# A change to a kernel

A Trainium2 kernel in Tile. Each change is traced through the code before it is run; then its result is given, and at the end why.

## The inputs

From the reference program:

~~~python
D_MODEL = 1024
BATCH = 1
SEQ = 1024
DEPTH = 1
MIX_WIDTH = D_MODEL
POOL_WIDTH = MIX_WIDTH // 2
POOL_WINDOWS = (2, 4, 8, 16)
N_POOL_GROUPS = len(POOL_WINDOWS)
POOL_GROUP_DIM = POOL_WIDTH // N_POOL_GROUPS
RET_WIDTH = MIX_WIDTH - POOL_WIDTH
RET_HEADS = 4
RET_HEAD_DIM = RET_WIDTH // RET_HEADS
RET_CHUNK = 128
ROPE_BASE = 10000.0
IN_WIDTH = POOL_WIDTH + 4 * RET_WIDTH
D_FF = 2816
EPS = 1e-6
kernel_name = "macaron_pool_retention_hybrid"
_drawn_inputs = setup_inputs
def setup_inputs(seed: int = 0) -> dict:
    key = jax.random.key(seed)
    ks = jax.random.split(key, 20)
    f32 = jnp.float32
    def nrm(k, shape, fan_in):
        return jax.random.normal(k, shape, f32) * (fan_in ** -0.5)
    def gain(k, shape):
        return 1.0 + 0.05 * jax.random.normal(k, shape, f32)
    L = DEPTH
    return {
        "x": jax.random.normal(ks[0], (BATCH, SEQ, D_MODEL), f32),
        "ffn1_norm": gain(ks[1], (L, D_MODEL)),
        "ffn1_w1": nrm(ks[2], (L, D_MODEL, D_FF), D_MODEL),
        "ffn1_w3": nrm(ks[3], (L, D_MODEL, D_FF), D_MODEL),
        "ffn1_w2": nrm(ks[4], (L, D_FF, D_MODEL), D_FF),
        "mix_norm": gain(ks[5], (L, D_MODEL)),
        "w_in": nrm(ks[6], (L, D_MODEL, IN_WIDTH), D_MODEL),
        "pool_w": nrm(ks[7], (L, N_POOL_GROUPS, POOL_GROUP_DIM, POOL_GROUP_DIM), POOL_GROUP_DIM),
        "pool_scale": gain(ks[8], (L, POOL_WIDTH)),
        "ret_norm": gain(ks[9], (L, RET_WIDTH)),
        "w_out": nrm(ks[10], (L, MIX_WIDTH, D_MODEL), MIX_WIDTH),
        "ffn2_norm": gain(ks[11], (L, D_MODEL)),
        "ffn2_w1": nrm(ks[12], (L, D_MODEL, D_FF), D_MODEL),
        "ffn2_w3": nrm(ks[13], (L, D_MODEL, D_FF), D_MODEL),
        "ffn2_w2": nrm(ks[14], (L, D_FF, D_MODEL), D_FF),
        "final_norm": gain(ks[15], (D_MODEL,)),
    }
def setup_inputs(seed=0):
    import zlib
    import numpy as np
    out = dict(_drawn_inputs(seed))
    spreads = {}
    factors = {'ret_norm': 3.411, 'ffn2_norm': 3.474}
    for name, (base, spread) in spreads.items():
        noise = np.random.default_rng([zlib.crc32(name.encode()), seed]).standard_normal(out[name].shape)
        drawn = base * np.exp(spread * noise) if base else spread * noise
        out[name] = __import__('jax').numpy.asarray(drawn.astype(out[name].dtype))
    for name, factor in factors.items():
        out[name] = (out[name] * factor).astype(out[name].dtype)
    return out
~~~

## The kernel

This version passes the check below.

~~~python
from collections import deque
from contextlib import ExitStack
from itertools import chain
import concourse.bass as bass
import concourse.tile as tile
from concourse import mybir
from concourse._compat import with_exitstack
F32 = mybir.dt.float32
F32R = mybir.dt.float32r
AF = mybir.ActivationFunctionType
ALU = mybir.AluOpType
PSUM = bass.MemoryType.PSUM
DRAM = bass.MemoryType.DRAM
P = 128
T = 1024
D = 1024
FF = 2816
NK = D // P
NF = FF // P
NP = NF // 2
HT = 512
EPS = 1e-6
HEADS = 4
WINDOWS = (2, 4, 8, 16)
U = 512
PAD = 16
SPARE = 32
LEAD = 4
AHEAD = 3
N_PLAIN = 3
STEPS = (
    ("11", "11", 0, True),
    ("12", "21", 1, True),
    ("s2", "t2", 0, False),
    ("s1", "t1", 2, True),
    ("s3", "t3", 0, False),
    ("s4", "22", 2, False),
    ("22", "t4", 0, False),
)
TS = {"t2": 0, "t1": 1, "t4": 2, "t3": 3}
GS = {"t3": 0, "t1": 1, "t4": 2, "t2": 3}
BLOCKS = {"11": 0, "12": 1, "21": 2, "22": 3}
@with_exitstack
def block(ctx, tc, a):
    nc = tc.nc
    const = ctx.enter_context(tc.tile_pool(name="const", bufs=1))
    edge = ctx.enter_context(tc.tile_pool(name="edge", bufs=1, side="right"))
    nc.vector.memset(edge.tile([P, 248], F32, name="edge")[:, :1], 0.0)
    rp = ctx.enter_context(tc.tile_pool(name="rp", bufs=1))
    wp = ctx.enter_context(tc.tile_pool(name="wp", bufs=3))
    tp = ctx.enter_context(tc.tile_pool(name="tp", bufs=1))
    pp = ctx.enter_context(tc.tile_pool(name="pp", bufs=8, space=PSUM))
    dp = ctx.enter_context(tc.tile_pool(name="dp", bufs=1, space=DRAM))
    ones = const.tile([P, P], F32R, name="ones")
    raw = wp.tile([P, U], F32, name="raw", tag="raw")
    nc.vector.memset(raw[:, :P], 1.0)
    nc.scalar.copy(ones, raw[:, :P])
    cols = const.tile([P, 40], F32, name="cols")
    g_ffn1, g_mix, g_ffn2, g_fin = (cols[:, 8 * i:8 * i + 8] for i in range(4))
    g_ret, s_pool = cols[:, 32:36], cols[:, 36:40]
    invc = const.tile([P, 16], F32, name="invc")
    rcol = const.tile([P, NK], F32, name="rcol")
    nc.vector.memset(const.tile([P, SPARE], F32, name="spare")[:, :1], 0.0)
    def ps(n=HT):
        t = pp.tile([P, HT], F32, name="ps", tag="ps")
        return t[:, :n]
    def split(src, hi, lo):
        nc.scalar.copy(hi, src)
        nc.vector.tensor_tensor(out=lo, in0=src, in1=hi.bitcast(F32), op=ALU.subtract)
    def sub(out, x, y):
        nc.vector.tensor_tensor(out=out, in0=x, in1=y, op=ALU.subtract)
    early = {}
    def fetch(*key, into=None):
        if key not in early:
            raw = wp.tile([P, U], F32, name="raw", tag="raw")
            nc.sync.dma_start(out=raw, in_=a[key[0]][key[1:]])
            early[key] = into or tuple(wp.tile([P, U], F32R, name="w" + p, tag="w" + p) for p in "hl")
            split(raw, *early[key])
    def unit(*key, then=None):
        fetch(*key)
        if then:
            fetch(*then)
        return early.pop(key)
    def mm3(out, l, r, start, stop, chained=False):
        (lh, ll), (rh, rl) = l, r
        nc.tensor.matmul(out, lh, rh, start=start, stop=False, skip_group_check=chained)
        nc.tensor.matmul(out, ll, rh, start=False, stop=False, skip_group_check=chained)
        nc.tensor.matmul(out, lh, rl, start=False, stop=stop, skip_group_check=chained)
    def cut(pair, *idx):
        return tuple(x[idx] for x in pair)
    def blk(pair, i):
        return cut(pair, slice(None), slice(i * P, i * P + P))
    def halves(n=2):
        return [slice(i * T // n, (i + 1) * T // n) for i in range(n)]
    HV = halves()
    temps = [None]
    def short(tag, w, dt=F32):
        return temps[0](tag, dt)[:, :w]
    def rstd(r, n):
        w = r.shape[-1]
        hi, lo = short("n0", w, F32R), short("n1", w, F32R)
        split(r, hi, lo)
        yield
        o = ps(w)
        nc.tensor.matmul(o, ones, hi, start=True, stop=False)
        nc.tensor.matmul(o, ones, lo, start=False, stop=True)
        yield from root(o, r, n)
    def root(o, r, n):
        w = r.shape[-1]
        v = short("n2", w)
        nc.vector.tensor_scalar(out=v, in0=o, scalar1=1.0 / n, scalar2=EPS, op0=ALU.mult, op1=ALU.add)
        yield
        nc.scalar.activation(r, v, AF.Abs_reciprocal_sqrt)
        yield
        s = short("rs", w)
        nc.vector.tensor_tensor(out=s, in0=r, in1=r, op=ALU.mult)
        nc.vector.tensor_tensor(out=s, in0=s, in1=v, op=ALU.mult)
        nc.vector.tensor_scalar(out=s, in0=s, scalar1=-0.5, scalar2=1.5, op0=ALU.mult, op1=ALU.add)
        nc.vector.tensor_tensor(out=r, in0=r, in1=s, op=ALU.mult)
    class Norm:
        def __init__(self, sq):
            self.r = rp.tile([P, T], F32, name="r", tag="r")
            self.sq, self.n = sq, 0
        def add(self, x, sl, first, eng=None):
            w = sl.stop - sl.start
            if first:
                nc.scalar.activation(self.r[:, sl], x, AF.Square)
                return
            self.n += 1
            sq = self.sq(self.n)[:, :w]
            nc.scalar.activation(sq, x, AF.Square)
            (eng or nc.vector).tensor_tensor(out=self.r[:, sl], in0=self.r[:, sl], in1=sq, op=ALU.add)
        def finish(self, sl):
            for _ in rstd(self.r[:, sl], D):
                pass
        def last(self, x, sl, n):
            first = not hasattr(self, "o")
            if first:
                self.o = ps(sl.stop - sl.start)
                nc.tensor.matmul(self.o, ones.bitcast(F32), self.r[:, sl], start=True, stop=False)
            self.n += 1
            sq = self.sq(self.n)[:, :sl.stop - sl.start]
            nc.scalar.activation(sq, x, AF.Square)
            if not first:
                nc.tensor.matmul(self.o, ones.bitcast(F32), self.prev, start=False, stop=False)
            self.prev = sq
            if n == 0:
                nc.tensor.matmul(self.o, ones.bitcast(F32), sq, start=False, stop=True)
                for _ in root(self.o, self.r[:, sl], D):
                    pass
    def scale_split(x, gain, hi, lo):
        nc.scalar.activation(hi, x, AF.Copy, scale=gain)
        nc.vector.scalar_tensor_tensor(
            out=lo, in0=x, scalar=gain, in1=hi.bitcast(F32), op0=ALU.mult, op1=ALU.subtract
        )
    class Weights:
        def __init__(self, sets, into):
            self.into, self.pools = into, None
            self.units, self.tiles = [], []
            for n, (src, names) in enumerate(sets):
                at = len(self.units)
                if names is SEVEN:
                    src, i = src
                    for b, need in (("21", 0), ("11", 0), ("12", 1), ("22", 0)):
                        self.tiles.append(((n, b), at + need, a[src][i, BLOCKS[b]]))
                    self.units += [(n, name, False) for name in SEVEN]
                else:
                    for k, (i, b) in enumerate(names):
                        self.tiles.append(((n, i, b), at + k, a[src][i, BLOCKS[b]]))
                        self.units.append((n, (i, b), n == len(sets) - 1))
            self.last_at = at
            self.raw, self.ready, self.at, self.loaded = {}, {}, 0, 0
            self.n_raw = self.n_slot = 0
        def load(self, upto):
            while self.loaded < len(self.tiles) and self.tiles[self.loaded][1] <= upto:
                key, _, part = self.tiles[self.loaded]
                pool = wp if self.pools is None or self.n_raw % 5 < 3 else self.pools
                self.n_raw += self.pools is not None
                t = self.raw[key] = pool.tile([P, U], F32, name="raw", tag="raw")
                nc.sync.dma_start(out=t, in_=part)
                self.loaded += 1
        def slot(self, kept):
            if kept and self.into and self.at - self.last_at >= 4:
                return self.into(self.at - self.last_at - 4)
            pool = wp if self.pools is None or self.n_slot % 5 < 3 else self.pools
            self.n_slot += 1
            return tuple(pool.tile([P, U], F32R, name="w" + p, tag="w" + p) for p in "hl")
        def make(self):
            n, name, kept = self.units[self.at]
            self.load(self.at + AHEAD)
            key = (n, *name) if isinstance(name, tuple) else (n, name)
            split(self.raw[(n, "s2") if name == "s4" else key], *(pair := self.slot(kept)))
            self.ready[self.at] = pair
            if name in ("11", "12", "s2", "s1"):
                out, x, y = {"11": ("s1", "21", "22"), "12": ("s2", "s1", "11"), "s2": ("s3", "11", "21"),
                             "s1": ("s2", "s2", "12")}[name]
                if name != "s1":
                    self.raw[n, out] = self.pools.tile([P, U], F32, name="S", tag="S")
                nc.vector.tensor_tensor(out=self.raw[n, out], in0=self.raw[n, x], in1=self.raw[n, y], op=ALU.add)
            self.at += 1
        def upto(self, i):
            while self.at <= min(i, len(self.units) - 1):
                self.make()
    PLAIN4 = ("11", "21", "12", "22")
    INNER4 = ("11", "12", "21", "22")
    SEVEN = tuple(s[0] for s in STEPS)
    class Ffn:
        def __init__(self, name, fl, gain, last, into=None):
            self.fl, self.gain = fl, gain
            seq = [("up", i) for i in range(3)]
            for i in range(NP - 2):
                seq += [("down", i), ("up", 2 * i + 3), ("up", 2 * i + 4)]
            self.seq = seq + [("up", NF - 1)]
            sets = []
            for kind, i in self.seq:
                if kind == "up":
                    sets.append((name + "_w13", [(i, b) for b in PLAIN4]) if i < N_PLAIN else ((name + "_w13", i), SEVEN))
                else:
                    sets.append(((name + "_w2s", i), SEVEN))
            sets.append((name + "_w2c", [(i, INNER4[s]) for s, i in last]))
            self.w = Weights(sets, into)
            self.p, self.tt, self.todo, self.held, self.i = {}, {}, deque(), [], 0
        def ctile(self):
            return self.fl.tile([P, 3, HT], F32, name="c", tag="c")
        def otile(self, name="o", dt=F32):
            return self.fl.tile([P, 2, HT], dt, name=name, tag="o", bufs=6)
        def plain(self):
            for c in ("11", "21", "22"):
                self.p[c] = self.fl.tile([P, 2, 4, HT], F32R, name="p" + c, tag="p" + c)
            self.p["12"] = self.fl.tile([P, 2, 4, HT], F32R, name="p12", tag="gt")
        def part(self, c, j):
            if c in TS:
                return self.tt[j][:, 0, TS[c]], self.tt[j][:, 1, TS[c]]
            return self.p[c][:, 0, j], self.p[c][:, 1, j]
        def temps(self):
            f = {}
            def get(tag, dt):
                which = int(tag in ("n0", "n1"))
                if which not in f:
                    f[which] = self.otile("n", (F32, F32R)[which])
                return f[which][:, int(tag in ("n1", "rs"))]
            return get
        def signed(self, out, x, y):
            nc.vector.scalar_tensor_tensor(out=out, in0=x, scalar=-1.0, in1=y, op0=ALU.mult, op1=ALU.subtract)
        def scaled(self, j, load):
            x = self.xs[j] = []
            for dh in range(2):
                d = j + 4 * dh
                t = self.otile("xs")
                nc.scalar.activation(t, load(t, d), AF.Copy, scale=self.gain[:, d:d + 1])
                x.append(t)
        xs = {}
        def sums(self, j):
            x = self.xs[j]
            (x11, x12), (x21, x22) = ((t[:, 0], t[:, 1]) for t in x)
            sub(x22, x22, x12)
            sub(x12, x11, x12)
            self.signed(x11, x22, x11)
            self.signed(x21, x11, x21)
            g = self.tt[j] = tp.tile([P, 2, 4, HT], F32R, name=f"t{j}", tag=f"t{j}")
            for i, t in enumerate(x):
                split(t, g[:, 0, 2 * i:2 * i + 2], g[:, 1, 2 * i:2 * i + 2])
        def next(self, lead=LEAD):
            self.w.upto(self.i)
            pair = self.w.ready.pop(self.i)
            self.i += 1
            return pair
        def after(self, lead=LEAD, n=1):
            self.w.upto(self.i - 1 + lead)
            for _ in range(n + (len(self.todo) > 3)):
                if self.todo:
                    self.todo.popleft()()
        def up_plain(self, fb, r, feed=None, hooks={}):
            acc = {}
            for s, b in enumerate(PLAIN4):
                wu = self.next()
                w, kk = int(b[0]) - 1, int(b[1]) - 1
                if w not in acc:
                    acc[w] = [ps() for _ in HV]
                for k in range(4):
                    kb = 4 * kk + k
                    if feed:
                        feed(4 * s + k)
                    for h in range(2):
                        mm3(acc[w][h], blk(wu, k), self.part(f"{kk + 1}{h + 1}", k), kb == 0, kb == NK - 1)
                    if feed and s == 0 and k < 3:
                        self.w.upto(k + 1)
                if s in hooks:
                    hooks[s]()
                if not feed or s:
                    self.after(LEAD - (s < 2 if feed else 0))
            c, gq, at = self.ctile(), self.gq_of(fb), 2 * (fb % 2)
            def scaled(w):
                for h, sl in enumerate(HV):
                    nc.vector.tensor_tensor(out=gq[:, at + h] if w else c[:, h], in0=acc[w][h], in1=r[:, sl], op=ALU.mult)
            def mult():
                x = gq[:, at:at + 2]
                nc.vector.scalar_tensor_tensor(out=x, in0=x, scalar=-1.0, in1=c[:, 0:2], op0=ALU.mult, op1=ALU.mult)
            self.todo += [lambda: scaled(0), lambda: self.silu(c), lambda: scaled(1), mult]
            self.gated(fb)
        def silu(self, c):
            nc.scalar.activation(c[:, 0:2], c[:, 0:2], AF.Silu)
        def gq_of(self, fb):
            if fb % 2 == 0:
                self.gq = self.fl.tile([P, 4, HT], F32, name="gq", tag="gq")
            return self.gq
        def gated(self, fb):
            gq = self.gq
            n = fb // 2
            if n >= NP - 2:
                def room():
                    tag = ("gt", "p11")[n - NP + 2]
                    self.gl[n] = self.fl.tile([P, 2, 4, HT], F32R, name="gl", tag=tag)
                def two(at):
                    g = self.gl[n]
                    split(gq[:, at:at + 2], g[:, 0, at:at + 2], g[:, 1, at:at + 2])
                if fb % 2 == 0:
                    self.held = [lambda: (room(), two(0))]
                else:
                    self.todo.append(lambda: two(2))
                return
            def first():
                self.gt = self.fl.tile([P, 2, 4, HT], F32R, name="gt", tag="gt")
                self.gp = self.gpool.tile([P, 2, 3, HT], F32R, name="gp", tag="gp")
                split(gq[:, 0], self.gp[:, 0, 0], self.gp[:, 1, 0])
            def t1():
                sub(gq[:, 1], gq[:, 0], gq[:, 1])
                split(gq[:, 1], self.gt[:, 0, 1], self.gt[:, 1, 1])
            def second():
                split(gq[:, 2:4], self.gp[:, 0, 1:3], self.gp[:, 1, 1:3])
            def ts():
                self.signed(gq[:, 3], gq[:, 1], gq[:, 3])
                self.signed(gq[:, 0], gq[:, 3], gq[:, 0])
                self.signed(gq[:, 2], gq[:, 3], gq[:, 2])
            def whole():
                for i in (slice(2, 4), slice(0, 1)):
                    split(gq[:, i], self.gt[:, 0, i], self.gt[:, 1, i])
            if fb % 2 == 0:
                self.held = [first, t1]
            else:
                self.todo += [second, ts, whole]
        gl = {}
        def release(self):
            self.todo += self.held
            self.held = []
        def up(self, fb, r):
            banks, c, gq, at = {}, self.ctile(), self.gq_of(fb), 2 * (fb % 2)
            for name, part, b, opens in STEPS:
                wu = self.next()
                if opens:
                    banks[b] = ps()
                o = banks[b]
                for k in range(4):
                    mm3(o, blk(wu, k), self.part(part, k), opens and k == 0, k == 3, True)
                if name == "11":
                    nc.scalar.copy(c[:, 0], o)
                elif name == "12":
                    nc.vector.tensor_tensor(out=c[:, 0], in0=o, in1=c[:, 0], op=ALU.add)
                elif name == "s2":
                    nc.scalar.copy(c[:, 1], o)
                elif name == "s1":
                    nc.scalar.copy(c[:, 2], o)
                elif name == "s3":
                    nc.vector.tensor_tensor(out=c[:, 2], in0=o, in1=c[:, 2], op=ALU.add)
                    nc.vector.tensor_tensor(out=gq[:, at + 1], in0=c[:, 2], in1=r[:, HV[1]], op=ALU.mult)
                elif name == "s4":
                    nc.vector.tensor_tensor(out=c[:, 1], in0=o, in1=c[:, 1], op=ALU.add)
                    nc.vector.tensor_tensor(out=c[:, 0:2], in0=c[:, 0:2], in1=r.rearrange("p (h t) -> p h t", h=2), op=ALU.mult)
                    self.silu(c)
                else:
                    nc.vector.tensor_tensor(out=gq[:, at], in0=o, in1=r[:, HV[0]], op=ALU.mult)
                    x = gq[:, at:at + 2]
                    nc.vector.tensor_tensor(out=x, in0=x, in1=c[:, 0:2], op=ALU.mult)
                self.after()
            self.gated(fb)
        def down(self, accum=ALU.add):
            g, gp = self.gt, self.gp
            banks, out = {}, {}
            shares = {"11": ("11", True, False), "12": ("11", False, True), "s2": ("12", True, False),
                      "s1": ("22", True, False), "s3": ("22", False, True), "s4": ("12", False, True),
                      "22": ("21", True, True)}
            for name, part, b, opens in STEPS:
                wu = self.next()
                if opens:
                    banks[b] = [ps() for _ in range(4)]
                rhs = (g[:, 0, GS[part]], g[:, 1, GS[part]]) if part in GS else tuple(
                    gp[:, i, ("11", "21", "22").index(part)] for i in range(2))
                q, first, final = shares[name]
                half = -0.5 if q[0] == "1" else 0.5
                if first:
                    out[q] = [self.otile() for _ in range(2)]
                for j in range(4):
                    mm3(banks[b][j], blk(wu, j), rhs, opens, True, True)
                for j in range(4):
                    o, x = banks[b][j], out[q][j // 2][:, j % 2]
                    if first:
                        nc.scalar.activation(x, o, AF.Copy, scale=half)
                    else:
                        nc.vector.scalar_tensor_tensor(out=x, in0=o, scalar=half, in1=x, op0=ALU.mult, op1=ALU.add)
                    if final and j % 2:
                        to = hq[int(q[0]) - 1, int(q[1]) - 1, j - 1:j + 1].rearrange("j p t -> p j t")
                        nc.gpsimd.dma_start(out=to, in_=out[q][j // 2], accum_op=accum)
                self.after()
        def last(self, runs, fill, done):
            y = [self.fl.tile([P, 4, 2, HT], F32, name="y", tag=t) for t in ("p21", "p22")]
            for hs in ([slice(0, 2)] if len(runs) == 1 else [slice(0, 1), slice(1, 2)]):
                for d in range(0, NK, 4 // (2 * (hs.stop - hs.start))):
                    n = 4 // (2 * (hs.stop - hs.start))
                    for h in range(hs.start, hs.stop):
                        nc.sync.dma_start(
                            out=y[d // 4][:, d % 4:d % 4 + n, h], in_=hq[d // 4, h, d % 4:d % 4 + n].rearrange("j p t -> p j t")
                        )
            self.y = y
            y = [y[d // 4][:, d % 4].rearrange("p h t -> p (h t)") for d in range(NK)]
            while self.todo:
                self.todo.popleft()()
            acc, kept = {}, {}
            def share(ri, d, n):
                if (n, d // 2) not in kept:
                    kept[n, d // 2] = self.next()
                    self.w.upto(self.i + LEAD - 2)
                wu = kept[n, d // 2]
                if (ri, d) not in acc:
                    acc[ri, d] = [ps(sl.stop - sl.start) for sl in runs[ri]]
                g = self.gl[NP - 2 + n]
                for o, sl in zip(acc[ri, d], runs[ri]):
                    h, at = sl.start // HT, slice(sl.start % HT, sl.start % HT + sl.stop - sl.start)
                    for f in range(2):
                        mm3(o, blk(wu, 2 * (d % 2) + f), (g[:, 0, 2 * f + h, at], g[:, 1, 2 * f + h, at]), n == f == 0, n == f == 1)
            def finish(ri, d):
                share(ri, d, 1)
                for o, sl in zip(acc.pop((ri, d)), runs[ri]):
                    nc.vector.scalar_tensor_tensor(
                        out=y[d][:, sl], in0=o, scalar=-0.5, in1=y[d][:, sl], op0=ALU.mult, op1=ALU.add
                    )
                done(y, d, ri)
            items = [(ri, d) for ri in range(len(runs)) for d in range(NK)]
            for it in items[:fill]:
                share(*it, 0)
            for it in items[:fill]:
                finish(*it)
            for it in items[fill:]:
                share(*it, 0)
                finish(*it)
    def fl_pool(name):
        return tc.tile_pool(name=name, bufs=1, reuse_waits="tile")
    def wb_pool(name):
        return tc.tile_pool(name=name, bufs=2, reuse_waits="tile", side="right")
    class Extra:
        def __init__(self, pool):
            self.pool = pool
        def tile(self, shape, dt, name, tag):
            return self.pool.tile(shape, dt, name=name, tag=tag, bufs={"raw": 2, "S": 3}.get(tag, 2))
    hq = dp.tile([2, 2, 4, P, HT], F32, name="h_dram", tag="h_dram")
    flp = fl_pool("f1")
    fl = flp.__enter__()
    wbp = wb_pool("wb1")
    f1 = Ffn("f1", fl, g_ffn1, [(s, i) for s in range(4) for i in (NP - 2, NP - 1)])
    f1.w.pools = Extra(wbp.__enter__())
    gpp = fl_pool("gp1")
    f1.gpool = gpp.__enter__()
    nc.scalar.dma_start(out=cols, in_=a["cols"])
    nc.scalar.dma_start(out=invc, in_=a["invc"])
    f1.plain()
    temps[0] = f1.temps()
    sq1 = fl.tile([P, 2, T], F32, name="sq", tag="gq")
    n1 = Norm(lambda n: sq1[:, n % 2])
    xin = [tp.tile([P, 4, 2, HT], F32, name="x", tag=t) for t in ("t3", "t2")]
    xin = [xin[k // 4][:, k % 4] for k in range(NK)]
    def x_load(k):
        nc.sync.dma_start(out=xin[k], in_=a["x"][k // 4, :, k % 4].rearrange("h p t -> p h t"))
    nc.sync.dma_start(out=xin[0][:, 0], in_=a["x"][0, 0, 0])
    def feed1(step):
        if step == 0:
            return
        if step >= NK:
            n1.add(xin[step - NK].rearrange("p h t -> p (h t)"), slice(0, T), step == NK)
            return
        for n in {1: (3,), 2: (4, 5), 3: (6, 7)}.get(step, ()):
            x_load(n)
        x_split(step)
    def x_split(k):
        for h in range(2):
            scale_split(xin[k][:, h], g_ffn1[:, k:k + 1], *f1.part(f"{k // 4 + 1}{h + 1}", k % 4))
    def first_ups(f, r, feed, hooks):
        for fb in range(N_PLAIN):
            f.release()
            f.up_plain(fb, r, None if fb else feed, {s: h for s in range(4) if (h := hooks.get((fb, s)))})
    def finish_both(n, f):
        for sl in HV:
            temps[0] = f.temps()
            n.finish(sl)
    f1.w.upto(0)
    nc.sync.dma_start(out=xin[0][:, 1], in_=a["x"][0, 1, 0])
    x_load(1)
    x_load(2)
    x_split(0)
    def early_hooks(n, f, load):
        hooks = {(1, 0): lambda: finish_both(n, f)}
        for j, at in enumerate(((1, 2), (1, 3), (2, 0), (2, 1))):
            def hook(j=j):
                if j < 3:
                    f.scaled(j, load)
                if j == 2:
                    f.scaled(3, load)
                f.sums(j)
            hooks[at] = hook
        return hooks
    first_ups(f1, n1.r, feed1, early_hooks(n1, f1, lambda t, d: xin[d]))
    def body(f, r, base=None):
        for kind, i in f.seq[N_PLAIN:]:
            if kind == "up":
                f.release()
                f.up(i, r)
            elif i or base is None:
                f.down()
            else:
                f.down(ALU.bypass)
                for q in range(4):
                    nc.gpsimd.dma_start(out=hq[q // 2, q % 2], in_=base[q // 2, q % 2], accum_op=ALU.add, max_dma_last_dim=8192)
    body(f1, n1.r, a["x"])
    um, nm = [], [None]
    def done1(y, d, ri):
        if not um:
            for m in range(4):
                t = tp.tile([P, 2, 2, T], F32R, name=f"um{m}", tag=f"t{m}")
                um.extend((t[:, i, 0], t[:, i, 1]) for i in range(2))
            sq = fl.tile([P, 2, T], F32, name="sq", tag="gq")
            nm[0] = Norm(lambda n: sq[:, n % 2])
        nc.gpsimd.dma_start(out=hq[d // 4, :, d % 4].rearrange("h p t -> p h t"), in_=y[d].rearrange("p (h t) -> p h t", h=2))
        scale_split(y[d], g_mix[:, d:d + 1], um[d][0], um[d][1])
        nm[0].add(y[d], slice(0, T), d == 0)
        if d == 6:
            fetch("w_t", 3, 0)
    f1.release()
    f1.last([HV], 2, done1)
    gpp.__exit__(None, None, None)
    flp.__exit__(None, None, None)
    wbp.__exit__(None, None, None)
    u, r = um, nm[0].r
    cr = tc.tile_pool(name="cr", bufs=1, reuse_waits="tile", side="right")
    cpool = cr.__enter__()
    ma = tc.tile_pool(name="ma", bufs=1, reuse_waits="tile")
    pool = ma.__enter__()
    temps[0] = lambda tag, dt: pool.tile([P, HT], dt, name=tag, tag="t1" if tag == "rs" else tag, bufs=2 if tag == "rs" else 1)
    cat = [None] * 8
    cosr = pool.tile([P, T], F32, name="cosr")
    sinr = pool.tile([P, T], F32, name="sinr")
    r_dram = dp.tile([1, T], F32, name="r_dram", tag="r_dram")
    blks = [("w_t", b, kk) for b in (3, 2, 1, 0, 4, 8, 12, 5, 9, 13, 6, 10, 14, 7, 11, 15) for kk in range(2)]
    follow = dict(zip(blks, blks[1:] + [("w_o", 0, 1)]))
    follow["w_t", 12, 1] = ("w_v", 0, 0)
    follow["w_t", 14, 1] = ("w_v", 1, 0)
    def proj(blk, evac, late=None):
        acc = [ps() for _ in HV]
        for kk in range(2):
            wu = unit("w_t", blk, kk, then=follow["w_t", blk, kk])
            for k in range(4):
                kb = 4 * kk + k
                st = cut(wu, slice(None), slice(k * P, k * P + P))
                for h, sl in enumerate(HV):
                    mm3(acc[h], st, cut(u[kb], slice(None), sl), kb == 0, kb == NK - 1)
                if late and kb in late:
                    late[kb]()
                if kb < NK - 1:
                    yield
        for h, sl in enumerate(HV):
            evac(sl, acc[h])
        yield
    def run(gen, n=None):
        while n is None or n > 0:
            if next(gen, run) is run:
                return
            n = None if n is None else n - 1
    def proj_v(pair):
        vh = pool.tile([P, NK, 256], F32R, name="vh", tag="vh")
        vl = pool.tile([P, NK, 256], F32R, name="vl", tag="vl")
        for t0 in (0, 4):
            acc = [ps(256) for _ in range(4)]
            for q in range(4):
                last = ("w_t", 5 + 2 * pair, 0) if t0 else ("w_v", pair, 0)
                wu = unit("w_v", pair, q, then=("w_v", pair, q + 1) if q < 3 else last)
                for kb in (2 * q, 2 * q + 1):
                    rhs = cut(wu, slice(None), slice(kb % 2 * 256, kb % 2 * 256 + 256))
                    for i, o in enumerate(acc):
                        tb = t0 + i
                        mm3(o, cut(u[kb], slice(None), slice(tb * P, tb * P + P)), rhs, kb == 0, kb == NK - 1)
            for i, o in enumerate(acc):
                tb = t0 + i
                scale_split(o, rcol[:, tb:tb + 1], vh[:, tb], vl[:, tb])
        return vh, vl
    def rope(name):
        n = 2 if name == "q" else 1
        w, bufs = (HT, 3) if name == "q" else (T, 2)
        out = [
            tuple(pool.tile([P, w], F32R, name=name + p, tag=name + p, bufs=bufs) for p in "hl") for _ in range(n)
        ]
        todo = []
        def evac(sl, o):
            e = pool.tile([P, HT], F32, name="e", tag="e", bufs=2)
            f = pool.tile([P, HT], F32, name="f", tag="t1", bufs=2)
            nc.vector.tensor_tensor(out=e, in0=o, in1=cosr[:, sl], op=ALU.mult)
            nc.scalar.copy(f[0:64], o[64:128])
            nc.scalar.copy(f[64:128], o[0:64])
            nc.gpsimd.tensor_tensor(out=f, in0=f, in1=sinr[:, sl], op=ALU.mult)
            nc.gpsimd.tensor_tensor(out=e, in0=e, in1=f, op=ALU.add)
            todo.append((e, cut(out[0], slice(None), sl) if n == 1 else out[sl.start // HT]))
        def late():
            e, pair = todo.pop(0)
            split(e, *pair)
        return out, evac, late
    def gate():
        sg = pool.tile([P, T], F32, name="sg", tag="sg", bufs=2)
        def evac(sl, o):
            nc.vector.tensor_tensor(out=sg[:, sl], in0=o, in1=r[:, sl], op=ALU.mult)
            nc.scalar.activation(sg[:, sl], sg[:, sl], AF.Silu)
        return sg, evac
    acc, parts, decs = {}, {}, {}
    def scores(hd, h, j):
        if hd not in decs:
            decs[hd] = pool.tile([P, T], F32, name="dec", tag="dec", bufs=1)
            nc.sync.dma_start(out=decs[hd], in_=a["decay"][hd])
        q, k = qs[hd][h], ks[hd][0]
        at = max(0, j * P - h * HT)
        n, off = HT - at, h * HT + at - j * P
        s = ps(n)
        mm3(s, cut(k, slice(None), slice(j * P, j * P + P)), cut(q, slice(None), slice(at, HT)), True, True)
        e = pool.tile([P, HT], F32, name="p", tag="t0", bufs=2)[:, :n]
        ph = pool.tile([P, HT], F32R, name="ph", tag="ph", bufs=2)[:, :n]
        pl = pool.tile([P, HT], F32R, name="pl", tag="pl", bufs=2)[:, :n]
        nc.vector.tensor_tensor(out=e, in0=s, in1=decs[hd][:, off:off + n], op=ALU.mult)
        split(e, ph, pl)
        parts[hd, h, j] = (ph, pl), at
    def values(hd, h, j):
        if j == 0:
            acc[hd, h] = ps()
        p, at = parts.pop((hd, h, j))
        vs = slice(hd % 2 * P, hd % 2 * P + P)
        mm3(acc[hd, h][:, at:], cut(vs_of[hd // 2], slice(None), j, vs), p, j == 0, j == 4 * h + 3)
    def close(hd, h):
        if h == 0:
            if hd == HEADS - 1:
                cat[4 + hd] = cat_tile(7)
            else:
                cat[4 + hd] = tuple(cpool.tile([P, T], F32R, name=f"c{p}{hd}") for p in "hl")
        sl, o = HV[h], acc.pop((hd, h))
        y, ro = (pool.tile([P, HT], F32, name=n, tag=n, bufs=b) for n, b in (("y", 1), ("ro", 2)))
        nc.scalar.activation(ro, o, AF.Square)
        nc.vector.scalar_tensor_tensor(
            out=y, in0=o, scalar=g_ret[:, hd:hd + 1], in1=sgs[hd][:, sl], op0=ALU.mult, op1=ALU.mult
        )
        yield from rstd(ro, P)
        nc.vector.tensor_tensor(out=y, in0=y, in1=ro, op=ALU.mult)
        split(y, *cut(cat[4 + hd], slice(None), sl))
    cats = {}
    def cat_tile(i):
        m = i // 2
        if m not in cats:
            cats[m] = tp.tile([P, 2, 2, T], F32R, name=f"cat{m}", tag=f"t{m}")
        return cats[m][:, i % 2, 0], cats[m][:, i % 2, 1]
    pool_dram = dp.tile([4, P, T], F32, name="pool_dram", tag="pool_dram")
    wpu = unit("pool_w")
    def pool_in(gi):
        w = WINDOWS[gi]
        t = pool.tile([P, T + 64], F32, name="pu", tag="vh")
        nc.vector.memset(t[:, 0:PAD], 0.0)
        out = []
        def evac(sl, o):
            nc.vector.tensor_tensor(out=t[:, PAD + sl.start:PAD + sl.stop], in0=o, in1=r[:, sl], op=ALU.mult)
            if sl is not HV[-1]:
                return
            cur, step = t, 1
            for lv in range(gi + 1):
                nxt = pool.tile([P, T + 64], F32, name="pw", tag=("vl", "dec")[lv % 2])
                lo = 2 << lv
                nc.vector.tensor_tensor(
                    out=nxt[:, lo:PAD + T], in0=cur[:, lo:PAD + T], in1=cur[:, lo - step:PAD + T - step], op=ALU.add
                )
                cur, step = nxt, step * 2
            x, s = t[:, PAD:PAD + T], cur[:, PAD:PAD + T]
            nc.vector.tensor_tensor(out=s[:, :w], in0=s[:, :w], in1=invc[:, :w], op=ALU.mult)
            nc.vector.tensor_tensor(out=x[:, :w], in0=s[:, :w], in1=x[:, :w], op=ALU.subtract)
            nc.vector.scalar_tensor_tensor(
                out=x[:, w:], in0=s[:, w:], scalar=1.0 / w, in1=x[:, w:], op0=ALU.mult, op1=ALU.subtract
            )
            hi, lo = tuple(pool.tile([P, T], F32R, name="e" + p, tag="k" + p, bufs=2) for p in "hl")
            split(x, hi, lo)
            out.extend((hi, lo))
        return out, evac
    def pool_out(gi, e):
        for h, sl in enumerate(HV):
            o = ps()
            mm3(o, cut(wpu, slice(None), slice(gi * P, gi * P + P)), cut(e, slice(None), sl), True, True)
            s = pool.tile([P, HT], F32, name="po", tag="t0", bufs=2)
            nc.scalar.activation(s, o, AF.Copy, scale=s_pool[:, gi:gi + 1])
            nc.gpsimd.dma_start(out=pool_dram[gi, :, sl], in_=s)
    es = {}
    begun = []
    for n, gi in enumerate((3, 2, 1, 0)):
        es[gi], ev = pool_in(gi)
        begun.append(proj(gi, ev))
        run(begun[-1], NK - 1)
        if n < 2:
            nm[0].finish(HV[n])
        if n > 0:
            run(chain(*begun))
            begun = []
        if n == 1:
            nc.sync.dma_start(out=cosr, in_=a["cos"])
            nc.sync.dma_start(out=sinr, in_=a["sin"])
            nc.gpsimd.tensor_tensor(out=cosr, in0=cosr, in1=r, op=ALU.mult)
            nc.gpsimd.tensor_tensor(out=sinr, in0=sinr, in1=r, op=ALU.mult)
            nc.sync.dma_start(out=r_dram, in_=r[0:1, :])
            nc.sync.dma_start(out=rcol, in_=r_dram.rearrange("o (c p) -> p (o c)", p=P))
    qs, ks, sgs, vs_of, late_ks = {}, {}, {}, {}, []
    def heads_proj(hd):
        qs[hd], eq, late = rope("q")
        yield from proj(4 + hd, eq)
        ks[hd], ek, late_k = rope("k")
        yield from proj(8 + hd, ek, {5: late, 7: late})
        sgs[hd], eg = gate()
        late_ks.append(late_k)
        yield from proj(12 + hd, eg, {5: late_k})
    first = heads_proj(0)
    pool_out(3, es[3])
    run(first, NK)
    pool_out(2, es[2])
    run(first, NK)
    pool_out(1, es[1])
    run(first)
    vs_of[0] = proj_v(0)
    pool_out(0, es[0])
    wo = {}
    early_kb, rest = (4, 5), (0, 1, 2, 3, 6)
    calls = [(d, kbs) for kbs in (early_kb, rest) for d in range(2)]
    calls += [(2, range(7)), (3, range(7)), (0, (7,)), (1, (7,)), (4, range(NK)), (2, (7,)), (5, range(NK)), (3, (7,))]
    calls += [(6, range(NK)), (7, range(NK))]
    plan = [("w_o", d, n) for d, kbs in calls for n in dict.fromkeys(kb // 4 for kb in kbs)]
    def w_out(d, kbs):
        begun = d in wo
        if not begun:
            wo[d] = [ps() for _ in HV]
        at = None
        for kb in kbs:
            if kb // 4 != at:
                at, wu = kb // 4, unit(*plan.pop(0), then=plan[0] if plan else None)
                if len(plan) > 1 and d > 2:
                    fetch(*plan[1])
            st = cut(wu, slice(None), slice(kb % 4 * P, kb % 4 * P + P))
            for h, sl in enumerate(HV):
                mm3(wo[d][h], st, cut(cat[kb], slice(None), sl), not begun, kb == NK - 1)
            begun = True
            yield
    def pool_back():
        for gi in range(4):
            cat[gi] = cat_tile(gi)
            for sl in HV:
                raw = wp.tile([P, U], F32, name="raw", tag="raw")
                nc.sync.dma_start(out=raw, in_=pool_dram[gi, :, sl])
                split(raw, cat[gi][0][:, sl], cat[gi][1][:, sl])
                yield
    steps = [(hd, h, j) for hd in range(HEADS) for h in range(2) for j in range(4 * (h + 1))]
    closing = []
    fill = heads_proj(1)
    run(fill, 2)
    scores(*steps[0])
    for i, (hd, h, j) in enumerate(steps):
        if h == j == 0:
            if 0 < hd < 3:
                fill = heads_proj(hd + 1)
            elif hd == 3:
                back = pool_back()
                fill = chain(*(w_out(*call) for call in calls[:4]))
        if i + 1 < len(steps):
            scores(*steps[i + 1])
        if h == 0 and j == 2:
            late_ks.pop(0)()
        n = 2 if hd < 3 or i % 12 < 2 else 1
        if hd == 3:
            run(back, n)
        run(fill, n)
        values(hd, h, j)
        for c in closing:
            if c[0][0] == i:
                run(c[1], 1)
                c[0].pop(0)
        closing = [c for c in closing if c[0]]
        if j == 4 * h + 3:
            closing.append(([i + 2, i + 3, i + 4], close(hd, h)))
            run(closing[-1][1], 1)
            if h:
                run(fill)
                if hd == 1:
                    vs_of[1] = proj_v(1)
    fill = chain(w_out(*calls[4]), w_out(*calls[5]))
    run(fill, 3)
    run(closing[0][1], 1)
    run(fill, 1)
    run(closing[0][1])
    run(fill)
    ma.__exit__(None, None, None)
    flp = fl_pool("f2")
    fl = flp.__enter__()
    keep = {}
    def into(n):
        if "t" not in keep:
            keep["t"] = tp.tile([P, 4, 2, U], F32R, name="wk", tag="t1")
        return keep["t"][:, n, 0], keep["t"][:, n, 1]
    order = [(s, NP - 2 + n) for s, n in ((0, 0), (1, 0), (0, 1), (1, 1), (2, 0), (2, 1), (3, 0), (3, 1))]
    f2 = Ffn("f2", fl, g_ffn2, order, into)
    f2.plain()
    sq2 = fl.tile([P, 2, T], F32, name="sq", tag="gq")
    n2 = Norm(lambda n: sq2[:, n % 2])
    hin = {}
    def h_again(x, d):
        nc.gpsimd.dma_start(out=x, in_=hq[d // 4, :, d % 4].rearrange("h p t -> p h t"))
        return x
    for d in range(6):
        hin[d] = f2.otile("h")
        h_again(hin[d], d)
    for d, kbs in calls[6:]:
        run(w_out(d, kbs))
        if kbs[-1] != NK - 1:
            continue
        if not plan and f2.w.loaded == 0 and f2.w.at == 0:
            f2.w.load(1)
        if d in (1, 2):
            hin[5 + d] = f2.otile("h")
            h_again(hin[5 + d], 5 + d)
        for h, sl in enumerate(HV):
            x = hin[d][:, h]
            nc.vector.tensor_tensor(out=x, in0=wo[d][h], in1=x, op=ALU.add)
            scale_split(x, g_ffn2[:, d:d + 1], *f2.part(f"{d // 4 + 1}{h + 1}", d % 4))
        nc.gpsimd.dma_start(out=hq[d // 4, :, d % 4].rearrange("h p t -> p h t"), in_=hin[d])
        n2.add(hin[d].rearrange("p h t -> p (h t)"), slice(0, T), d == 0)
    cr.__exit__(None, None, None)
    wbp = wb_pool("wb2")
    f2.w.pools = Extra(wbp.__enter__())
    gpp = fl_pool("gp2")
    f2.gpool = gpp.__enter__()
    f2.w.upto(2)
    first_ups(f2, n2.r, None, early_hooks(n2, f2, h_again))
    body(f2, n2.r)
    nf = [None]
    def done2(y, d, ri):
        sl = RUNS[ri][0]
        if nf[0] is None:
            sq = fl.tile([P, 4, HT], F32, name="sq", tag="gq")
            nf[0] = Norm(lambda n: sq[:, n % 4])
        if sl.stop == T and d > NK - 3:
            temps[0] = f2.temps()
            nf[0].last(y[d][:, sl], sl, NK - 1 - d)
        else:
            nf[0].add(y[d][:, sl], sl, d == 0)
        for _ in range(1 + ri // 2):
            if gives:
                gives.popleft()()
        if ri and d == 3:
            temps[0] = f2.temps()
            nf[0].finish(RUNS[ri - 1][0])
            gives.extend(lambda k=k, sl=RUNS[ri - 1][0]: give(y, k, sl) for k in range(NK))
        elif ri == len(RUNS) - 1 and d > NK - 3:
            for k in range(NK - 2) if d == NK - 2 else (d - 1, d):
                nc.scalar.activation(y[k][:, sl], y[k][:, sl], AF.Copy, scale=g_fin[:, k:k + 1])
            if d == NK - 1:
                while gives:
                    gives.popleft()()
                n, h = sl.stop - sl.start, slice(sl.start % HT, sl.stop % HT or HT)
                for m in range(4):
                    x = f2.y[m // 2][:, m % 2 * 2:m % 2 * 2 + 2, sl.start // HT, h]
                    nc.vector.tensor_tensor(
                        out=x, in0=x, in1=nf[0].r[:, sl].unsqueeze(1).to_broadcast([P, 2, n]), op=ALU.mult
                    )
                    (nc.sync, nc.scalar)[m % 2].dma_start(
                        out=a["out"][2 * m:2 * m + 2, :, sl].rearrange("k p t -> p k t"), in_=x
                    )
    gives = deque()
    def give(y, k, sl):
        nc.vector.scalar_tensor_tensor(
            out=y[k][:, sl], in0=y[k][:, sl], scalar=g_fin[:, k:k + 1], in1=nf[0].r[:, sl], op0=ALU.mult, op1=ALU.mult
        )
        nc.sync.dma_start(out=a["out"][k, :, sl], in_=y[k][:, sl])
    RUNS = [[HV[0]], [slice(512, 768)], [slice(768, 1024)]]
    f2.release()
    f2.last(RUNS, 4, done2)
    wbp.__exit__(None, None, None)
    gpp.__exit__(None, None, None)
    flp.__exit__(None, None, None)
def _tables(np):
    f = np.float32
    half = 64
    inv = f(1.0) / (f(10000.0) ** (np.arange(0, P, 2, dtype=f) / f(P)))
    ang = np.arange(T, dtype=f)[:, None] * inv[None, :]
    cos, sin = np.cos(ang).astype(f).T, np.sin(ang).astype(f).T
    cos2 = np.concatenate([cos, cos], 0)
    sin2 = np.concatenate([-sin, sin], 0)
    lg = np.log1p(-np.exp2(f(-5.0) - np.arange(HEADS, dtype=f))).astype(f).astype(np.float64)
    rel = np.arange(T)[None, :] - np.arange(P)[:, None]
    dec = np.exp(lg[:, None, None] * np.maximum(rel, 0)[None]) * (rel >= 0)[None] * float(P) ** -0.5
    invc = np.tile((1.0 / np.arange(1, 17)).astype(f)[None], (P, 1))
    return cos2, sin2, dec.astype(f), invc
def _arrange(np, i):
    c = np.ascontiguousarray
    def lhs(w):
        k, n = w.shape
        return c(w.reshape(2, 4, P, n // P, P).transpose(3, 0, 2, 1, 4).reshape(n // P, 2, P, U))
    def w13(w1, w3):
        return c(np.concatenate([lhs(w1), lhs(w3)], 1))
    def w2c(w):
        b = w.reshape(NP, 2, P, 4, 2, P)
        return c(b.transpose(0, 3, 2, 4, 1, 5).reshape(NP, 4, P, U))
    def w2s(w):
        b = w.reshape(NP, 2, P, 2, 4, P)
        return c(b.transpose(0, 3, 1, 2, 4, 5).reshape(NP, 4, P, U))
    w_in = i["w_in"][0]
    pool, q, k, v, g = (w_in[:, 512 * j:512 * j + 512] for j in range(5))
    wt = np.concatenate([lhs(pool), lhs(q), lhs(k), lhs(g)], 0)
    wv = v.reshape(4, 2, P, 2, 256).transpose(3, 0, 2, 1, 4).reshape(2, 4, P, U)
    colv = lambda z: z.reshape(-1, P).T
    cols = np.concatenate(
        [colv(i[n]) for n in ("ffn1_norm", "mix_norm", "ffn2_norm", "final_norm", "ret_norm", "pool_scale")], 1
    )
    cos2, sin2, dec, invc = _tables(np)
    return {
        "x": c(i["x"][0].T.reshape(2, 4, P, 2, HT).transpose(0, 3, 1, 2, 4)),
        "cols": c(cols),
        "f1_w13": w13(i["ffn1_w1"][0], i["ffn1_w3"][0]),
        "f1_w2c": w2c(i["ffn1_w2"][0]),
        "f1_w2s": w2s(i["ffn1_w2"][0]),
        "w_t": c(wt),
        "w_v": c(wv),
        "pool_w": c(i["pool_w"][0].transpose(1, 0, 2).reshape(P, 512)),
        "w_o": lhs(i["w_out"][0]),
        "f2_w13": w13(i["ffn2_w1"][0], i["ffn2_w3"][0]),
        "f2_w2c": w2c(i["ffn2_w2"][0]),
        "f2_w2s": w2s(i["ffn2_w2"][0]),
        "cos": c(cos2),
        "sin": c(sin2),
        "decay": c(dec),
        "invc": c(invc),
    }
def kernel(**inputs):
    import numpy as np
    import concourse.bacc as bacc
    from concourse.bass_utils import run_bass_kernel_spmd
    arrays = _arrange(np, {n: np.asarray(v) for n, v in inputs.items()})
    nc = bacc.Bacc("TRN2", target_bir_lowering=False, num_devices=1, dynamic_dma_scratch_size=4096)
    args = {
        n: nc.dram_tensor(f"in_{n}", v.shape, mybir.dt.from_np(v.dtype), kind="ExternalInput").ap()
        for n, v in arrays.items()
    }
    args["out"] = nc.dram_tensor("out_y", (NK, P, T), F32, kind="ExternalOutput").ap()
    with tile.TileContext(nc) as tc:
        block(tc, args)
    r = run_bass_kernel_spmd(nc, [{f"in_{n}": v for n, v in arrays.items()}], core_ids=[0])
    y = r.results[0]["out_y"]
    return np.ascontiguousarray(y.reshape(D, T).T).reshape(1, T, D)
~~~

## The check

Each version is built for the chip and then run in the instruction-level simulator with its race detector on. The run must end, and the outputs must be finite and agree with the reference within bounds. A version can fail by a data race, a semaphore race, a deadlock, NaN or inf, wrong values, a read of memory that it has not written, or a refusal by the build. The simulator fills memory that was never written with NaN and refuses most reads of bytes that still belong to an earlier tile. Tile gives a tile its slot at its first write; tiles of one tag take their slots in the order in which the code first writes them, while other ready work may be reordered; a deadlock over slots is found when the kernel is built.

## Change 1, to the kernel above

~~~diff
--- before.py
+++ after.py
@@ -214,7 +214,7 @@
             sets = []
             for kind, i in self.seq:
                 if kind == "up":
-                    sets.append((name + "_w13", [(i, b) for b in PLAIN4]) if i < N_PLAIN else ((name + "_w13", i), SEVEN))
+                    sets.append((name + "_w13", [(i, b) for b in (PLAIN4, INNER4, PLAIN4)[i]]) if i < N_PLAIN else ((name + "_w13", i), SEVEN))
                 else:
                     sets.append(((name + "_w2s", i), SEVEN))
             sets.append((name + "_w2c", [(i, INNER4[s]) for s, i in last]))
@@ -272,7 +272,7 @@
                     self.todo.popleft()()
         def up_plain(self, fb, r, feed=None, hooks={}):
             acc = {}
-            for s, b in enumerate(PLAIN4):
+            for s, b in enumerate((PLAIN4, INNER4, PLAIN4)[fb]):
                 wu = self.next()
                 w, kk = int(b[0]) - 1, int(b[1]) - 1
                 if w not in acc:
@@ -296,7 +296,12 @@
             def mult():
                 x = gq[:, at:at + 2]
                 nc.vector.scalar_tensor_tensor(out=x, in0=x, scalar=-1.0, in1=c[:, 0:2], op0=ALU.mult, op1=ALU.mult)
-            self.todo += [lambda: scaled(0), lambda: self.silu(c), lambda: scaled(1), mult]
+            steps = [lambda: scaled(0), lambda: self.silu(c), lambda: scaled(1), mult]
+            if fb:
+                for step in steps:
+                    step()
+            else:
+                self.held0 = steps
             self.gated(fb)
         def silu(self, c):
             nc.scalar.activation(c[:, 0:2], c[:, 0:2], AF.Silu)
@@ -373,7 +378,7 @@
                     nc.vector.tensor_tensor(out=x, in0=x, in1=c[:, 0:2], op=ALU.mult)
                 self.after()
             self.gated(fb)
-        def down(self, accum=ALU.add):
+        def down(self):
             g, gp = self.gt, self.gp
             banks, out = {}, {}
             shares = {"11": ("11", True, False), "12": ("11", False, True), "s2": ("12", True, False),
@@ -399,7 +404,7 @@
                         nc.vector.scalar_tensor_tensor(out=x, in0=o, scalar=half, in1=x, op0=ALU.mult, op1=ALU.add)
                     if final and j % 2:
                         to = hq[int(q[0]) - 1, int(q[1]) - 1, j - 1:j + 1].rearrange("j p t -> p j t")
-                        nc.gpsimd.dma_start(out=to, in_=out[q][j // 2], accum_op=accum)
+                        nc.gpsimd.dma_start(out=to, in_=out[q][j // 2], accum_op=ALU.add)
                 self.after()
         def last(self, runs, fill, done):
             y = [self.fl.tile([P, 4, 2, HT], F32, name="y", tag=t) for t in ("p21", "p22")]
@@ -463,8 +468,9 @@
     nc.scalar.dma_start(out=invc, in_=a["invc"])
     f1.plain()
     temps[0] = f1.temps()
+    n1 = Norm(None)
     sq1 = fl.tile([P, 2, T], F32, name="sq", tag="gq")
-    n1 = Norm(lambda n: sq1[:, n % 2])
+    two = [n1.r, f1.otile("r1").rearrange("p h t -> p (h t)")]
     xin = [tp.tile([P, 4, 2, HT], F32, name="x", tag=t) for t in ("t3", "t2")]
     xin = [xin[k // 4][:, k % 4] for k in range(NK)]
     def x_load(k):
@@ -474,31 +480,49 @@
         if step == 0:
             return
         if step >= NK:
-            n1.add(xin[step - NK].rearrange("p h t -> p (h t)"), slice(0, T), step == NK)
+            square(step - NK)
             return
         for n in {1: (3,), 2: (4, 5), 3: (6, 7)}.get(step, ()):
             x_load(n)
         x_split(step)
+    def square(k):
+        x = xin[k].rearrange("p h t -> p (h t)")
+        if k < 2:
+            nc.scalar.activation(two[k], x, AF.Square)
+        else:
+            sq = sq1[:, k - 2] if k < 4 else f1.otile("sq").rearrange("p h t -> p (h t)")
+            nc.scalar.activation(sq, x, AF.Square)
+            nc.gpsimd.dma_start(out=two[k % 2], in_=sq, accum_op=ALU.add)
     def x_split(k):
         for h in range(2):
             scale_split(xin[k][:, h], g_ffn1[:, k:k + 1], *f1.part(f"{k // 4 + 1}{h + 1}", k % 4))
     def first_ups(f, r, feed, hooks):
         for fb in range(N_PLAIN):
-            f.release()
+            if fb != 1:
+                f.release()
             f.up_plain(fb, r, None if fb else feed, {s: h for s in range(4) if (h := hooks.get((fb, s)))})
     def finish_both(n, f):
+        if n is n1:
+            nc.vector.tensor_tensor(out=two[0], in0=two[0], in1=two[1], op=ALU.add)
         for sl in HV:
             temps[0] = f.temps()
             n.finish(sl)
+        f.held = f.held0 + f.held
+        f.release()
     f1.w.upto(0)
     nc.sync.dma_start(out=xin[0][:, 1], in_=a["x"][0, 1, 0])
     x_load(1)
     x_load(2)
     x_split(0)
-    def early_hooks(n, f, load):
-        hooks = {(1, 0): lambda: finish_both(n, f)}
-        for j, at in enumerate(((1, 2), (1, 3), (2, 0), (2, 1))):
+    def early_hooks(n, f, load, first=False):
+        hooks = {(1, 1): lambda: finish_both(n, f)} if first else {(1, 0): lambda: finish_both(n, f)}
+        for j, at in enumerate(((1, 2), (2, 0), (2, 2), (2, 3))):
             def hook(j=j):
+                if first:
+                    for d in range(3 * j, min(3 * j + 3, NK)):
+                        tc.keep_in_program_order(nc.sync.dma_start(
+                            out=hq[d // 4, :, d % 4].rearrange("h p t -> p h t"), in_=xin[d]
+                        ))
                 if j < 3:
                     f.scaled(j, load)
                 if j == 2:
@@ -506,19 +530,15 @@
                 f.sums(j)
             hooks[at] = hook
         return hooks
-    first_ups(f1, n1.r, feed1, early_hooks(n1, f1, lambda t, d: xin[d]))
-    def body(f, r, base=None):
+    first_ups(f1, n1.r, feed1, early_hooks(n1, f1, lambda t, d: xin[d], True))
+    def body(f, r):
         for kind, i in f.seq[N_PLAIN:]:
             if kind == "up":
                 f.release()
                 f.up(i, r)
-            elif i or base is None:
+            else:
                 f.down()
-            else:
-                f.down(ALU.bypass)
-                for q in range(4):
-                    nc.gpsimd.dma_start(out=hq[q // 2, q % 2], in_=base[q // 2, q % 2], accum_op=ALU.add, max_dma_last_dim=8192)
-    body(f1, n1.r, a["x"])
+    body(f1, n1.r)
     um, nm = [], [None]
     def done1(y, d, ri):
         if not um:
~~~

### Trace

1. Hunks in order.
 - `Weights` sets: block order of up 1 becomes `INNER4` ("11","12","21","22").
 - `up_plain`: loops in the same order for `fb` 1.
 - End of `up_plain`: steps scaled/silu/scaled/mult run at once for `fb` 1 and 2, and go to `self.held0` for `fb` 0 (tags c, gq, PSUM tag ps).
 - `down`: `accum_op` is always add.
 - `n1`, `two`, `square`: the sum of squares of x goes into `n1.r` and an "o" tile, by accumulating DMAs on gpsimd.
 - `first_ups`, `finish_both`: no release at `fb` 1; `held0 + held` are released after the norm.
 - `early_hooks`: new hook positions; for f1 the finish moves to (1,1) and `xin` is stored into `hq`.
 - `body`: the bypass first `down` and the DRAM-to-DRAM addition of x are gone.

2. Block order. Units of set n=1 are (1,"11"),(1,"12"),(1,"21"),(1,"22"), and the loop draws them in that order with `self.next()`. With b="12", w=0 and kk=1, so kb runs 4..7, with stop at kb=7; acc[0] starts at "11" and ends at "12". acc[1] opens at "21", kb=0. Tile keys come from the same names as `BLOCKS[b]`. The tuple index `[i]` is evaluated only for i<3. Weights and products match.

3. Does any consumer of `r` run before it exists? For `fb` 0 the four steps are only stored. For `fb` 1 they run after the loop, past hook (1,1) in f1 or (1,0) in f2. `held0` is set at the end of `up_plain(0)`, before either hook. Closed by `f.held = f.held0 + f.held`.

4. Does the todo queue keep the single c slot and the gq order? f1: at (1,1) the hook makes todo [scaled0, silu, scaled1, mult, first, t1], six entries; `after` pops 2. At (1,2) four remain and 2 go; at (1,3) `first` goes, leaving [t1]. Then `up_plain(1)` writes its c: the `mult` of `fb` 0, the last reader of the old c, already stands earlier. `gated(1)` gives [t1, second, ts, whole]. At (2,0) t1 and second go, at (2,1) ts, at (2,2) whole. New gq for `fb` 2 is written only after the loop. In f2 the queue starts one step sooner: [second, ts, whole] remain after `fb` 1, also drained by (2,2). `down(0)` follows up 2 and captures complete `self.gt` and `self.gp`. The next `first` is released only at up 3, after `down(0)`.

5. Can the slot of tag "gt" close a cycle? "p12" owns it, and its last read is block "21" of `fb` 2, at (2,1). t1's split into `gt` is coded at (2,0) in f1, so it must be delayed past those matmuls. Those matmuls need weights, parts 11/12 and banks; none depends on t1. In the old queue t1 was popped at (1,3), so the new place is later, nearer to the release. Direct steps of `fb` 1 use c and gq[:,2:4], not gt. `fb` 2's write of the new gq needs `whole`, which needs p12 released by (2,1) matmuls, which do not need that gq. No cycle.

6. PSUM slots, 8. `fb` 0 holds 4 until scaled(0) and scaled(1). `fb` 1 opens 2 at s=0, making 6. The norm in f1 at (1,1) takes one bank per half: 8. At (1,2) acc[1] of `fb` 1 needs 2: the norm banks are freed by `root`'s tensor_scalar, and scaled(0) of `fb` 0 is popped at (1,1). In f2 at (1,0) the count is the same 4+2+2=8, followed by scaled(0), before acc[1] at s=2. It fits exactly, and what frees the slots precedes the demand.

7. Tag "o", 6 slots. f1 first writes: r1, sq4, sq5, sq6, sq7, then the norm's n0/n1 tile as the sixth. The next can take sq4's slot, free when its DMA is done; the DMA depends on its source sq4 and on two[0]. r1 frees after `tensor_tensor(out=two[0], in0=two[0], in1=two[1])`. Later, hook j=2 writes four xs tiles, with the earlier ones freed by `sums`. No cycle.

8. Squares. Steps 8..15 call `square(0..7)`. k=0 and k=1 write `two[0]` and `two[1]` whole (1024 columns) by activation. k=2,3 use sq1[:,0] and [:,1]; k=4..7 use fresh tiles. DMAs add even k into two[0], odd into two[1], then one add joins them: all eight terms once. The Trainium skill's DMA page says an accumulate reads its destination and writes later, so overlapping accumulates lose data unless the earlier semaphore is awaited. The destination is a Tile tile, so each write after write on two[k%2] gets a wait, and the final add waits on both. The same page places accumulate on gpsimd, F32 to F32, without a cast. A row is 1024 elements, under the stated CCE maximum of 2048. sq1 shares tag gq; gq of `fb` 0 is first written after the norm, which awaits those DMAs. `Norm(None)` is safe: `n1.add` is no longer called.

9. Stores of x. j=0 stores d 0..2, j=1 stores 3..5, j=2 stores 6,7, and j=3 has the empty range(9,8). All 8 slices of `hq` are written at (1,2), (2,0), (2,2), before `down(0)`. Layout: `hq[d//4,:,d%4]` as p,h,t against `xin[d]` [P,2,HT], the layout `x_load` used. Nothing writes into `xin` afterwards: `scaled` writes to t. `hq` is a Tile DRAM tile, so sync stores and later gpsimd accumulates are ordered by dependencies. Since x is there already, adding every `down` gives the same sum as the removed base addition. `tc.keep_in_program_order` is not printed; its behaviour is not guessed at.

10. Slots t2, t3. `sums(2)` writes tag t2, held by xin 4..7. Hook j=2 stores 6,7 and runs scaled(2) and scaled(3) first; `sums(3)`, tag t3, comes at (2,3), after every read of xin 0..3. up 3 reads tt only afterwards. In f2 the positions move likewise, ahead of up 3.

11. Weighing. No fault is found. The riskiest new access is the chain of accumulating DMAs into `two[k % 2]` in SBUF, closed by Tile's tracked write-after-write on those tiles and by the joining add in `finish_both`. Second is the deferred `fb` 0 evacuation with exactly 8 banks, closed by scaled(0) being popped before s=2. Residual doubt is the unseen `keep_in_program_order` and builder limits. The forecast is a pass.

Verdict before the run: it passes the check (chance of passing: 82 in 100).

### Result

The version passed the check. It also gave the right result on a Trainium2 chip.

## Why change 1 passed

A near version deadlocked:

~~~text
DeadlockException: Deadlock detected!
Tile wh_587 (needed by I-589, InstTensorCopy from kernel.py::68) is waiting for a slot of tag 'wh' (without tag= or offset=, a tile's tag is its name) of pool 'wb1' (bufs=2); all of that tag's slots are held by wh_350, wh_411.
Tile ps_384 (needed by I-385, InstMatmult from kernel.py::105) is waiting for a slot of tag 'ps' (without tag= or offset=, a tile's tag is its name) of pool 'pp' (bufs=8); all of that tag's slots are held by ps_127, ps_128, ps_188, ps_189, ps_322, ps_323, ps_354, ps_355.
[cut]
~~~

From that version to this one:

~~~diff
--- before.py
+++ after.py
@@ -215,5 +215,5 @@
             for kind, i in self.seq:
                 if kind == "up":
-                    sets.append((name + "_w13", [(i, b) for b in PLAIN4]) if i < N_PLAIN else ((name + "_w13", i), SEVEN))
+                    sets.append((name + "_w13", [(i, b) for b in (PLAIN4, INNER4, PLAIN4)[i]]) if i < N_PLAIN else ((name + "_w13", i), SEVEN))
                 else:
                     sets.append(((name + "_w2s", i), SEVEN))
@@ -273,5 +273,5 @@
         def up_plain(self, fb, r, feed=None, hooks={}):
             acc = {}
-            for s, b in enumerate(PLAIN4):
+            for s, b in enumerate((PLAIN4, INNER4, PLAIN4)[fb]):
                 wu = self.next()
                 w, kk = int(b[0]) - 1, int(b[1]) - 1
~~~

The tightest place is the eight slots of tag `ps` around the moved norm. `fb` 0 now keeps its four accumulators until the norm, since `self.held0` is queued only in `finish_both`. In f1 that hook stands at (1,1). With `INNER4`, `fb` 1 runs "11" then "12", both w=0, so before the hook `acc[w] = [ps() for _ in HV]` has run only once: 4+2=6 banks. The norm's `o = ps(w)` finds room, `r` is finished, and scaled(0) of `fb` 0 frees two banks before "21" opens `acc[1]` at s=2.

The near version loops over `PLAIN4`, so "21" opens `acc[1]` at s=1, before the hook. The message then shows all eight slots held: likely ps_127, ps_128, ps_188, ps_189 for `fb` 0 and ps_322, ps_323, ps_354, ps_355 for `fb` 1. ps_384, likely the norm's bank, gets none. Every evacuation of the eight multiplies by `r`, which needs that bank, so the ring is closed; the wait of wh_587 likely follows from it.

The deciding rule comes from the code and the message: a bank is held until the last access to its tile, here the readers of the eight accumulators, and these need the norm. In the first kernel the hook at (1,0) preceded "21".

The trace in hindsight. Step 6 decided it: 4+2, the norm's banks, then scaled(0) "before acc[1] at s=2", with the s=2 following from the order in step 2. Recounted, the todo pops, the six "o" tiles and the eight banks agree with the code. Step 9 left `tc.keep_in_program_order` unseen, and step 8 leaned on Tile tracking the accumulates; the simulator run settles both for the check, and the chip run gave the right result.

To carry over. When evacuation of accumulators is deferred until a value that itself needs a PSUM bank, count the banks opened before that value's code, block by block in the weight order used, and leave one free for it.
